# A change to a kernel

A Trainium2 kernel in raw Bass. Each change is traced through the code before it is run; then its result is given, and at the end why.

## The inputs

From the reference program:

~~~python
D_MODEL = 1024
BATCH = 1
SEQ = 512
DEPTH = 2
CHUNK = 64
MEM_LEN = 256
EPS = 1e-6
NEG_INF = -1e30
A_Q_HEADS = 8
A_KV_HEADS = 2
A_HEAD_DIM = 64
A_WINDOW = 128
A_WIN_CHUNKS = A_WINDOW // CHUNK
A_WIDTH = A_Q_HEADS * A_HEAD_DIM
B_HEADS = 4
B_KEY_DIM = 128
B_VAL_DIM = 128
B_WIDTH = B_HEADS * B_VAL_DIM
ROT_BASE = 10000.0
C_WIDTH = D_MODEL
C_CONV = 3
X_HEADS = 4
X_HEAD_DIM = D_MODEL // X_HEADS
EVEN_SPLITS = (A_WIDTH,
               A_KV_HEADS * A_HEAD_DIM,
               A_KV_HEADS * A_HEAD_DIM,
               A_WIDTH,
               B_HEADS * B_KEY_DIM,
               B_HEADS * B_KEY_DIM,
               B_WIDTH,
               B_WIDTH)
EVEN_IN = sum(EVEN_SPLITS)
EVEN_SPLIT_POINTS = tuple(int(p) for p in np.cumsum(EVEN_SPLITS)[:-1])
MIX_WIDTH = A_WIDTH + B_WIDTH
ODD_IN = 4 * C_WIDTH
N_EVEN = (DEPTH + 1) // 2
N_ODD = DEPTH // 2
DEPTH_2 = 1
POOL_WINDOWS = (2, 4, 8, 16)
POOL_GROUPS = 4
POOL_GROUP_DIM = D_MODEL // 8
MLA_HEADS = 8
def setup_inputs(seed=0):
    out = dict(first_inputs(seed))
    for name, value in second_inputs(seed + 1).items():
        if name != "x":
            out[name + "_2"] = value
    return out
def setup_inputs(seed=0):
    import zlib
    import numpy as np
    out = dict(_drawn_inputs(seed))
    spreads = {}
    factors = {'e_norm': 3.01,
     'e_sink': 64.0,
     'o_norm': 2.917,
     'o_conv_b': 3.846,
     'c_norm': 8.0,
     'c_mem_norm': 8.0,
     'gate_b_2': 6.28,
     'q_norm_g_2': 5.214,
     'kv_norm_g_2': 5.827,
     'mem_norm_g_2': 8.0,
     'b_router_group_2': 64.0,
     'b_router_expert_2': 31.384,
     'pool_scale_2': 8.0,
     'ffn_norm_g_2': 4.813}
    for name, (base, spread) in spreads.items():
        noise = np.random.default_rng([zlib.crc32(name.encode()), seed]).standard_normal(out[name].shape)
        drawn = base * np.exp(spread * noise) if base else spread * noise
        out[name] = __import__('jax').numpy.asarray(drawn.astype(out[name].dtype))
    for name, factor in factors.items():
        out[name] = (out[name] * factor).astype(out[name].dtype)
    return out
~~~

## The kernel

This version passes the check below. Parts that the changes do not touch are left out, as marked.

~~~python
from contextlib import ExitStack
import numpy as np
import concourse.bass as bass
from concourse import mybir
F32 = mybir.dt.float32
F32R = mybir.dt.float32r
I32 = mybir.dt.int32
ALU = mybir.AluOpType
ACT = mybir.ActivationFunctionType
AX = mybir.AxisListType
P = 128
T = 512
TT = T // P
D = 1024
KT = D // P
# ... lines 16 to 21 left out
BANKS = 4
EXPERTS, GROUPS, FFN = 32, 4, 256
EPG = EXPERTS // GROUPS
SLOTS = 64
PAIRS = EXPERTS // 2
QUADS = EXPERTS // 4
# ... lines 28 to 55 left out
UNIT0, ACC0, RELEASE = {}, {}, []
_u = _a = _used = 0
for _name, _n, _accs, _ends in STREAM:
    UNIT0[_name], ACC0[_name] = _u, _a
# ... lines 60 to 85 left out
def build(nc, stream, x_in, mem_in, mem2_in, vectors, tables, decay, window, causal, pool_edge, positions, ident_in,
          router_w, router_b, iota_in, slot_in, before_in, w_gu, w_dn, out):
    ctx = ExitStack()
    with ctx:
        def sb(name, shape, dt=F32):
            return ctx.enter_context(nc.sbuf_tensor(name, shape, dt))
        def sem(name):
            return ctx.enter_context(nc.semaphore(name))
# ... lines 94 to 100 stand in the diff
        arena = sb("arena", [P, 11264])
        sumsq = sb("sumsq", [P, T])
        RB = sb("RB", [P, T])
        RBm = sb("RBm", [P, MEM])
        sq = sb("sq", [P, 2, T])
        ident = sb("ident", [P, P])
        ones = sb("ones", [P, P])
        vec = sb("vec", [P, N_VECTORS])
        root = sb("root", [P, 4])
        rc = sb("rc", [P, 4])
# ... lines 111 to 124 left out
        def early(name, shape, dt=F32):
            return before_experts.enter_context(nc.sbuf_tensor(name, shape, dt))
        w_ring = early("w_ring", [P, RING, D])
# ... lines 128 to 136 stand in the diff
        S = ps("S", [P, 2, T])
        TR = ps("TR", [P, T])
        O = ps("O", [P, T])
        def V(name, j):
            return vec[:, VECTORS[name][0] + j:VECTORS[name][0] + j + 1]
        def A(lo, *shape):
            n = int(np.prod(shape))
            v = arena[:, lo:lo + n]
            if len(shape) == 2:
                v = v.rearrange("p (a b) -> p a b", a=shape[0])
            return v
# ... lines 148 to 155 left out
        full = sem("acc_full")
        evac = sem("acc_evacuated")
# ... lines 158 to 162 left out
        col_root = sem("norm_root")
        diag = sem("norm_diag")
        bc_full = sem("norm_bc")
        rb_ready = sem("norm_ready")
        gate_done = sem("gate_done")
        y_ready = sem("y_ready")
# ... lines 169 to 176 left out
        o_full = sem("o_full")
# ... lines 178 to 180 left out
        sd_full = sem("decay_scores")
# ... lines 182 to 187 stand in the diff
        mem_land = [sem(f"mem_landed{i}") for i in range(3)]
# ... lines 189 to 194 left out
        fm_mid = sem("second_sum_scaled")
# ... lines 196 to 209 stand in the diff
        m_ready = sem("assigned_ready")
        rk_full = sem("rank_full")
        flag = sem("overflow_known")
        ex_gu = [[sem(f"expert_gu{p}{e}") for e in range(2)] for p in range(2)]
        ex_dn = [[sem(f"expert_down{p}{e}") for e in range(2)] for p in range(2)]
        sel_done = sem("select_ready")
        wsel_done = sem("weighted_ready")
        ws_ready = sem("slot_weight_ready")
        slots_up = sem("slots_moved")
        ga_full = sem("gathered")
# ... lines 220 to 232 left out
        x_add = sem("moe_added")
        moe_end = sem("moe_end")
        fin = sem("final_tiles")
        stored = sem("out_stored")
# ... lines 237 to 246 stand in the diff
        n = 0
# ... lines 248 to 250 left out
        YL = {}
# ... lines 252 to 255 left out
        SU = {}
# ... lines 257 to 260 left out
        GB = {}
# ... lines 262 to 270 left out
        swaP, swaPT = A(6144, 2, T), A(7168, 2, T)
        decayT = A(1024, 4, T)
        retSD = A(6144, 4, T)
        ret_root, ret_rinv = A(3072, T), A(3584, T)
        e_gs, e_y32, e_gl = A(8192, 2, T), A(9216, 2, T), A(10240, 2, T)
# ... lines 276 to 301 left out
        r_b, r_iota = A(288, 36), A(324, 32)
# ... lines 303 to 308 stand in the diff
        dn_w = [[[A(8192 + j * D, D) for j in range(2)], [ex_rings[:, 4096 + j * D:4096 + (j + 1) * D] for j in range(2)]],
                [[ex_rings[:, 6144 + j * D:6144 + (j + 1) * D] for j in range(2)],
                 [ex_rings[:, 8192:8192 + D], sq[:, :, :].rearrange("p a b -> p (a b)")]]]
        rank, wc = A(10240, 4, EXPERTS), A(10368, 4, EXPERTS)
        slot_id = A(10496, P)
        before = A(10624, P)
        wslot = A(10752, 2)
        count_max, overflow = A(10756, 1), A(10757, 1).bitcast(I32)
        counts = A(10760, EXPERTS)
        tok_hi = xa_hi[:, :, :].rearrange("p (t a) c -> p t (a c)", t=TT)
        tok_lo = xa_lo[:, :, :].rearrange("p (t a) c -> p t (a c)", t=TT)
        sel = yb_hi[:, 0:4, :].rearrange("p a b -> p (a b)")[:, 0:TT * 2 * P].rearrange("p (t s) -> p t s", t=TT)
        wsel = U[:, 6:8, :].rearrange("p a b -> p (a b)").rearrange("p (t s) -> p t s", t=TT)
# ... lines 322 to 334 left out
        def prob(probs, u, lo, hi):
            return probs[:, at(u), lo:hi] if at(u) < 2 else sq[:, at(u) - 2, lo:hi]
# ... lines 337 to 343 stand in the diff
            return (O[:, :], G[:, 0, :], TR[:, :], O[:, :])[j]
# ... lines 345 to 414 left out
        def _(act):
# ... lines 416 to 426 left out
            def unit_done(name, i):
                highs_through(UNIT0[name] + i + RING)
            def norm_tile(name, f, src, gain, dst, ready):
                i, base, sbase, n, w, split = NB[name]
                act.wait_ge(*ready)
# ... lines 432 to 438 stand in the diff
            def norm_root(name, width):
                i, _, _, n, w, _ = NB[name]
                act.wait_ge(col_full, i + 1)
                nc.scalar.activation(root[:, 0:w // P], O[:, 0:w // P], ACT.Sqrt, bias=eps[:, :],
                                     scale=1.0 / width).then_inc(col_root, 1)
# ... lines 444 to 461 left out
            def high_of(ready, src, dst):
                act.wait_ge(*ready)
                nc.scalar.activation(dst, src, ACT.Copy).then_inc(y_high, 1)
# ... lines 465 to 482 left out
            for u in range(3):
# ... lines 484 to 491 stand in the diff
                if u == 14:
# ... lines 493 to 498 stand in the diff
                act.wait_ge(rsum, h + 1)
                nc.scalar.activation(ret_root, ret_sums(h), ACT.Sqrt, bias=eps[:, :], scale=1.0 / P).then_inc(rroot, 1)
            def ret_high(h):
                high_of((y_ready, YB["ret"] + h + 1), e_y32[:, h % 2, :], yb_hi[:, 4 + h, :])
# ... lines 503 to 516 stand in the diff
                for f in range(KT):
                    norm_tile(name, f, raw[:, f, :], V(gain, f), mem_hi[:, f, :], (landed_sem, 16))
# ... lines 519 to 523 left out
            def residual(stage, norm, gain, split=True):
                for f in range(KT):
                    unit_done(stage, f)
                    norm_tile(norm, f, X[:, f, :], V(gain, f) if gain else None, xa_hi[:, f, :],
                              (evac, ACC0[stage] + f + 1))
# ... lines 529 to 658 left out
            act.dma_start(rw, router_w).then_inc(rt_land, 16)
            act.dma_start(r_b, router_b).then_inc(rt_land, 16)
            act.dma_start(r_iota, iota_in).then_inc(rt_land, 16)
            act.wait_ge(full, ACC0["g_mem"] + 16)
            for f in range(KT):
# ... lines 664 to 681 stand in the diff
                    nc.scalar.activation(xg[:, 2 * b:2 * b + 2, :], G[:, b, :].rearrange("p (a b) -> p a b", b=2 * P),
                                         ACT.Copy).then_inc(xg_a, 1)
# ... lines 684 to 711 left out
            def squares(again, added):
                base = NB["f2"][1] + again * KT
                for f in range(KT):
                    act.wait_ge(x_add, added + f + 1)
                    if f < 2:
                        act.wait_ge(ssq, base)
                    else:
                        act.wait_ge(ssq, base + f - 1)
                    if f == 0:
                        act.wait_ge(bc_full, NB["f2"][0])
                    nc.scalar.activation(sq[:, f % 2, :], X[:, f, :], ACT.Square).then_inc(xsq, 1)
            act.wait_ge(flag, 1)
            more = act.value_load(overflow[0:1, 0:1])
# ... lines 725 to 732 left out
        def _(dve):
# ... lines 734 to 736 left out
            def note(ins):
                ins.then_inc(dve_order, 1)
                state["n"] += 1
            def settle():
                dve.wait_ge(dve_order, state["n"])
            def do(ins):
                note(ins)
                settle()
            def norm_tile(name, f, src, gain, hi, lo):
                i, base, sbase, n, w, split = NB[name]
                if split:
                    dve.wait_ge(xhi, sbase + f + 1)
                    nc.vector.scalar_tensor_tensor(lo, src, gain, hi, ALU.mult, ALU.subtract).then_inc(xlo, 1)
                dve.wait_ge(xsq, base + f + 1)
                if f == 0:
                    if i:
                        dve.wait_ge(col_full, i)
                    nc.vector.tensor_copy(sumsq[:, 0:w], sq[:, (base + f) % 2, 0:w]).then_inc(ssq, 1)
                else:
                    dve.wait_ge(ssq, base + f)
                    nc.vector.tensor_tensor(sumsq[:, 0:w], sumsq[:, 0:w], sq[:, (base + f) % 2, 0:w],
                                            ALU.add).then_inc(ssq, 1)
            def norm_cols(name, dst):
                i, _, _, n, w, _ = NB[name]
                dve.wait_ge(col_root, i + 1)
                do(nc.vector.reciprocal(dst[:, 0:w // P], root[:, 0:w // P]))
                for t in range(w // P):
                    ins = nc.vector.tensor_scalar(sq[:, 0, t * P:(t + 1) * P], ident[:, :], dst[:, t:t + 1], None,
                                                  ALU.mult)
                    if t < w // P - 1:
# ... lines 767 to 773 stand in the diff
            def norm_end(name, cols, bc):
                norm_cols(name, cols)
                norm_bc(name, bc)
            def take(a):
                dve.wait_ge(full, a + 1)
            def scaled(a, dst, by, w=T):
                take(a)
                nc.vector.tensor_tensor(dst, G[:, a % BANKS, 0:w], by, ALU.mult).then_inc(evac, 1)
# ... lines 782 to 879 left out
            def swa_low(j):
# ... lines 881 to 928 stand in the diff
                for f in range(KT):
                    norm_tile(name, f, raw[:, f, :], V(gain, f), mem_hi[:, f, :], mem_lo[:, f, :])
            def residual(stage, norm, gain, beside=None, also=None):
# ... lines 932 to 1199 left out
            branch("g_mem", GB["mem"], last=True)
# ... lines 1201 to 1212 stand in the diff
                                                    ALU.mult, ALU.add))
            settle()
            lg, le = r_lg[:, :, 0:GROUPS], r_lg[:, :, GROUPS:36]
            def spread(v, n):
                return v.unsqueeze(2).broadcast_to([P, TT, n])
# ... lines 1218 to 1248 stand in the diff
            earlier = r_t[7]
            note(nc.vector.memset(earlier[:, 0, :], 0.0))
# ... lines 1251 to 1289 stand in the diff
                    nc.vector.tensor_copy(xg[:, 2 * b:2 * b + 2, :], G[:, b, :].rearrange("p (a b) -> p a b", b=2 * P)
                                          ).then_inc(xg_d, 1)
            def add(it, first, last):
                for f in range(first, last):
                    dve.wait_ge(sc_full, it * KT + (f + 1))
                    dve.wait_ge(x_add, it * KT + (f + 1))
# ... lines 1296 to 1305 left out
            def quad(it, r, before=True, more=True):
# ... lines 1307 to 1310 left out
                def results(p):
                    for c in range(2 * p, 2 * p + 2):
                        dve.wait_ge(ys_h, it * 4 + (c + 1))
                        nc.vector.scalar_tensor_tensor(ys_lo[:, c, :], G[:, c, :], wslot[:, p:p + 1],
                                                       ys_hi[:, c, :], ALU.mult, ALU.subtract).then_inc(ys_l, 1)
# ... lines 1316 to 1318 left out
                for p in range(2):
                    dve.wait_ge(st_full, it * 2 + (p + 1))
# ... lines 1321 to 1327 stand in the diff
                results(1)
                add(it, 0, 2)
                if more:
                    gathered(it + 1)
# ... lines 1332 to 1338 stand in the diff
                    quad(r + first, r)
# ... lines 1340 to 1364 left out
        def _(pe):
            pe.wait_ge(consts, 2)
            def mm(*args, **kw):
                return nc.tensor.matmul(*args, **kw)
            def three(out_ap, n, cols, hi, lo, first, last, weights_move=False):
                wh, wl = hi_ring[:, n % RING, cols], lo_ring[:, n % RING, cols]
                for i, (w, x) in enumerate(((wh, hi), (wh, lo), (wl, hi))):
                    a, b = (x, w) if weights_move else (w, x)
                    ins = mm(out_ap, a, b, start=first and i == 0, stop=last and i == 2)
                return ins
            def bank_free(a):
                if a >= BANKS:
                    pe.wait_ge(evac, a - BANKS + 1)
            def unit_ready(n):
                pe.wait_ge(low, n + 1)
            def tile(name, i, hi, lo, w=T, acc=None, k0=0, k=KT, part=0, ready=None):
                n = UNIT0[name] + i
                a = ACC0[name] + i if acc is None else acc
                unit_ready(n)
                bank_free(a)
                for kk in range(k):
                    if ready:
                        pe.wait_ge(*ready(kk))
                    b = part * k + kk
                    ins = three(G[:, a % BANKS, 0:w], n, slice(b * P, (b + 1) * P), hi[:, k0 + kk, 0:w],
                                lo[:, k0 + kk, 0:w], kk == 0, kk == k - 1)
                ins.then_inc(full, 1)
            def first_two(name, hi, lo, ready, cut, bank_ready=None):
                for ks in (range(cut), range(cut, KT)):
                    for i in range(2):
# ... lines 1395 to 1400 left out
                        for kk in ks:
                            pe.wait_ge(*ready(kk))
                            ins = three(G[:, a % BANKS, :], n, slice(kk * P, (kk + 1) * P), hi[:, kk, :],
# ... lines 1404 to 1409 stand in the diff
                    bank_free(a + t)
# ... lines 1411 to 1424 left out
            def norm_cols(name):
                i, base, _, n, w, _ = NB[name]
                pe.wait_ge(ssq, base + n)
                for t in range(w // P):
# ... lines 1429 to 1435 stand in the diff
                norm_cols(name)
# ... lines 1437 to 1440 left out
            def transposed(u, probs, blocks):
                pe.wait_ge(s_norm, u + 1)
                if u >= 1:
                    pe.wait_ge(pt_ready, u)
                for b in range(blocks):
                    ins = nc.tensor.transpose(TR[:, b * P:(b + 1) * P], prob(probs, u, b * P, (b + 1) * P),
                                              ident[:, :])
                ins.then_inc(t_full, 1)
# ... lines 1449 to 1482 left out
            def swa_values(u):
# ... lines 1484 to 1488 left out
                for h in range(2):
                    for kt in kts:
                        b = h * len(kts) + kt
                        ins = mm(O[:, t * P:(t + 1) * P], av[:, max(0, t - 1) + kt, h, :],
# ... lines 1493 to 1508 stand in the diff
                w = T - jt * P
                if m >= 2:
                    pe.wait_ge(sd_ready, m - 1)
# ... lines 1512 to 1530 stand in the diff
                    ins = mm(ret_o(h)[:, jt * P:T], bv[:, jt, h * P:(h + 1) * P], retSD[:, m % 4, 0:T - jt * P],
                             start=jt == 0, stop=jt == TT - 1)
                    if jt == TT - 1:
# ... lines 1534 to 1544 stand in the diff
                    if beside and f == 3:
# ... lines 1546 to 1708 left out
            for u in range(8):
# ... lines 1710 to 1713 left out
                if t == TT - 1:
                    pe.wait_ge(pt_ready, base + u + 1)
                    for h in range(2):
# ... lines 1717 to 1722 left out
                        ins.then_inc(o_full, 1)
            pe.wait_ge(o_free, 24 + 2)
            branch("g_mem", 0, lambda kk: (o_free, 24 + kk + 1))
            def router(kk):
                pe.wait_ge(rt_in, kk + 1)
# ... lines 1728 to 1767 stand in the diff
                            ins = mm(G[:, f // 2, (f % 2) * 2 * P:(f % 2 + 1) * 2 * P],
                                     part[:, t, f * P:(f + 1) * P], sel[:, t, :],
                                     start=t == 0 and i == 0, stop=t == TT - 1 and i == 1)
                    if f % 2 == 1:
                        ins.then_inc(ga_full, 1)
# ... lines 1773 to 1808 left out
            def quad(it, before=True, more=True):
# ... lines 1810 to 1834 left out
# ... lines 1835 to 1847 stand in the diff
# ... lines 1848 to 1861 left out
    aq, ak, av, ag, bq, bk, bv, bg = split(i["e_w_in"][0], (512, 128, 128, 512, 512, 512, 512, 512))
# ... lines 1863 to 1870 left out
    w_out = i["e_w_out"][0]
# ... lines 1872 to 1886 left out
    for half in range(2):
# ... lines 1888 to 1952 left out
def kernel(**inputs):
# ... lines 1954 to 1959 left out
    router = np.concatenate([i["w_router_group_2"][0], i["w_router_expert_2"][0]], axis=1)
# ... lines 1961 to 1978 left out
    args = [nc.dram_tensor(f"in_{k}_dram", v.shape, mybir.dt.from_np(v.dtype), kind="ExternalInput").ap() for k, v in arrays.items()]
# ... lines 1980 to 1988 left out
~~~

## The check

Each version is built for the chip and then run in the instruction-level simulator with its race detector on. The run must end, and the outputs must be finite and agree with the reference within bounds. A version can fail by a data race, a semaphore race, a deadlock, NaN or inf, wrong values, a read of memory that it has not written, or a refusal by the build. The simulator fills memory that was never written with NaN and refuses most reads of bytes that still belong to an earlier tile.

## Change 1, to the kernel above

~~~diff
--- before.py
+++ after.py
@@ -94,7 +94,6 @@
         X = sb("X", [P, KT, T])
         xa_hi = sb("xa_hi", [P, KT, T], F32R)
         xa_lo = sb("xa_lo", [P, KT, T], F32R)
-        yb_hi = sb("yb_hi", [P, KT, T], F32R)
         cm_hi = sb("cm_hi", [P, 5 * T], F32R)
         cm_lo = sb("cm_lo", [P, 5 * T], F32R)
         U = sb("U", [P, KT, T])
@@ -128,9 +127,11 @@
         hi_ring = early("hi_ring", [P, RING, D], F32R)
         lo_ring = early("lo_ring", [P, RING, D], F32R)
         yb_lo = early("yb_lo", [P, KT, T], F32R)
+        yb_hi = early("yb_hi", [P, KT, T], F32R)
         before_experts.close()
         ex_rings = sb("ex_rings", [P, 3 * RING * D])
         ex_low = sb("ex_low", [P, KT * T])
+        ex_raw = sb("ex_raw", [P, TT, D])
         def ps(name, shape):
             return ctx.enter_context(nc.psum_tensor(name, shape, F32))
         G = ps("G", [P, BANKS, T])
@@ -182,6 +183,7 @@
         rsq = sem("ret_square")
         rsum = sem("ret_sum")
         rroot = sem("ret_root")
+        gated = sem("ret_gated")
         vec_land = sem("vectors_landed")
         boot = sem("boot_loads")
         x_land = [sem(f"x_landed{f}") for f in range(KT)]
@@ -196,14 +198,15 @@
         rope_f = sem("rope_arg")
         rope_s = sem("rope_sine")
         rt_land = sem("router_landed")
-        h2_ready = sem("h2_ready")
+        rc_known = sem("ffn_norm_known")
+        tr_full = sem("rows_transposed")
+        raw_up = sem("rows_copied")
         rt_in = sem("router_input")
         rt_sum = sem("router_products")
         rt_copy = sem("router_copied")
         rt_full = sem("router_full")
         rt_d = sem("router_arg")
         rt_e = sem("router_exp")
-        tm_full = sem("by_token_full")
         tm_hi = sem("by_token_high")
         tm_lo = sem("by_token_low")
         rk_land = sem("rank_tables_landed")
@@ -237,10 +240,11 @@
         NORMS = [("e", KT, T, KT), ("m0", KT, MEM, KT), ("c0", KT, T, KT), ("o", KT, T, KT), ("m1", KT, MEM, KT),
                  ("c1", KT, T, KT), ("fm", 2 * KT, T, KT), ("kvd", 2, T, 2), ("qd", 3, T, 3),
                  ("m2", KT, MEM, KT), ("ffn", KT, T, 0), ("f2", KT, T, 0)]
-        NB = {}
+        NB, BC = {}, {}
         tiles = splits = 0
         for i, (name, n, w, split) in enumerate(NORMS):
             NB[name] = (i, tiles, splits, n, w, split)
+            BC[name] = i - (1 if name == "f2" else 0)
             tiles += n
             splits += split
         YB = {}
@@ -303,6 +307,7 @@
         r_lg = A(356, 4, 36)
         r_t = [A(512 + 128 * i, 4, 32) for i in range(8)]
         r_s = [A(1536 + 4 * i, 4) for i in range(16)]
+        r_iota64 = A(1600, 32)
         r_by_expert = A(2048, T)
         gu_w = [[A(4096, KT, 512), ex_low[:, :].rearrange("p (k n) -> p k n", k=KT)],
                 [A(0, KT, 512), ex_rings[:, 0:KT * 512].rearrange("p (k n) -> p k n", k=KT)]]
@@ -337,7 +342,7 @@
         def ret_o(h):
             return O[:, :] if h % 2 == 0 else TR[:, :]
         def ret_sums(h):
-            return G[:, (ACC0["e_bg"] + h + 2) % BANKS, :]
+            return G[:, 2 if h < 3 else 1, :]
         def x_o(j):
             return (O[:, :], G[:, 0, :], G[:, 1, :], O[:, :], TR[:, :], G[:, 0, :], G[:, 1, :], O[:, :])[j]
         def x2_o(j):
@@ -432,7 +437,7 @@
                 if base + f >= 2:
                     act.wait_ge(ssq, base + f - 1)
                 if f == 0 and i > 0:
-                    act.wait_ge(bc_full, i)
+                    act.wait_ge(bc_full, BC[name])
                 nc.scalar.activation(sq[:, (base + f) % 2, 0:w], src, ACT.Square).then_inc(xsq, 1)
                 if split:
                     nc.scalar.activation(dst, src, ACT.Identity, scale=gain).then_inc(xhi, 1)
@@ -484,8 +489,6 @@
                 swa_exp(u)
             for u in range(16):
                 j, t = divmod(u, TT)
-                if t == 0 and j:
-                    high_of((y_ready, YB["swa"] + j), e_y32[:, (j - 1) % 2, :], yb_hi[:, j - 1, :])
                 swa_copy(u)
                 if u + 3 < 16:
                     swa_exp(u + 3)
@@ -493,6 +496,9 @@
                     act.dma_start(decayT, decay).then_inc(decay_land, 16)
                 if t == 0:
                     unit_done("e_ag", j)
+                if t == 1 and j:
+                    high_of((y_ready, YB["swa"] + j), e_y32[:, (j - 1) % 2, :], yb_hi[:, j - 1, :])
+                if t == 2:
                     gate(ACC0["e_ag"] + j, GB["ag"] + j, e_gl, e_gs, ACT.Silu)
             high_of((y_ready, YB["swa"] + 4), e_y32[:, 1, :], yb_hi[:, 3, :])
             def ret_finish(h):
@@ -503,14 +509,15 @@
             for h in range(4):
                 unit_done("e_bg", h)
                 gate(ACC0["e_bg"] + h, GB["bg"] + h, e_gl, e_gs, ACT.Silu)
+                if h > 1:
+                    ret_high(h - 2)
                 if h:
                     ret_finish(h - 1)
                 act.wait_ge(o_full, 4 + h + 1)
                 if h == 3:
                     act.dma_start(Umem, mem_in).then_inc(mem_land[0], 16)
                 nc.scalar.activation(sq[:, 0, :], ret_o(h), ACT.Square).then_inc(rsq, 1)
-                if h:
-                    ret_high(h - 1)
+            ret_high(2)
             ret_finish(3)
             ret_high(3)
             def mem_norm(name, raw, landed_sem, gain, beside):
@@ -664,18 +671,27 @@
                 high_of((y_ready, YB["merged"] + f + 1), U[:, f, :], xa_hi[:, f, :])
             act.dma_start(slot_id, slot_in).then_inc(rk_land, 16)
             act.dma_start(before, before_in).then_inc(rk_land, 16)
-            residual("w_out", "ffn", None)
+            def raw_rows(f):
+                act.wait_ge(tr_full, f + 1)
+                src = (O[:, :], TR[:, :])[f % 2].rearrange("p (t n) -> p t n", t=TT)
+                nc.scalar.activation(ex_raw[:, :, f * P:(f + 1) * P], src, ACT.Copy).then_inc(raw_up, 1)
+            for f in range(KT):
+                unit_done("w_out", f)
+                norm_tile("ffn", f, X[:, f, :], None, None, (evac, ACC0["w_out"] + f + 1))
+                if f:
+                    raw_rows(f - 1)
             act.wait_ge(rt_sum, 1)
             nc.scalar.activation(r_by_expert[0:36, :], S[0:36, 1, :], ACT.Copy).then_inc(rt_copy, 1)
             norm_root("ffn", D)
+            raw_rows(KT - 1)
+            act.wait_ge(raw_up, KT)
+            act.wait_ge(rc_known, 1)
+            for t in range(TT):
+                nc.scalar.activation(tok_hi[:, t, :], ex_raw[:, t, :], ACT.Copy, scale=rc[:, t:t + 1]).then_inc(tm_hi, 1)
             act.wait_ge(rt_d, 1)
             nc.scalar.activation(r_t[0][:, :, 0:4], r_t[0][:, :, 0:4], ACT.Exp).then_inc(rt_e, 1)
             act.wait_ge(rt_d, 2)
             nc.scalar.activation(r_s[9], r_s[8], ACT.Exp).then_inc(rt_e, 1)
-            for i in range(2 * TT):
-                act.wait_ge(tm_full, i + 1)
-                t, c = divmod(i, 2)
-                nc.scalar.activation(tok_hi[:, t, c * T:(c + 1) * T], G[:, i % BANKS, :], ACT.Copy).then_inc(tm_hi, 1)
             def gathered(it):
                 for b in range(2):
                     act.wait_ge(ga_full, it * 4 + (b + 1))
@@ -767,7 +783,7 @@
                         note(ins)
                 ins.then_inc(diag, 1)
             def norm_bc(name, dst):
-                i, _, _, n, w, _ = NB[name]
+                i, w = BC[name], NB[name][4]
                 dve.wait_ge(bc_full, i + 1)
                 nc.vector.tensor_copy(dst[:, 0:w], TR[:, 0:w]).then_inc(rb_ready, 1)
                 dve.wait_ge(rb_ready, i + 1)
@@ -881,48 +897,61 @@
                 low_of(e_y32[:, j % 2, :], yb_hi[:, j, :], yb_lo[:, j, :], y_low)
             for u in range(3):
                 swa_max(u)
+            def swa_y(j):
+                g = GB["ag"] + j
+                dve.wait_ge(gate_done, g + 1)
+                dve.wait_ge(o_full, j + 1)
+                nc.vector.tensor_tensor(e_y32[:, j % 2, :], O[:, :], e_gs[:, g % 2, :], ALU.mult).then_inc(y_ready, 1)
             for u in range(16):
                 j, t = divmod(u, TT)
                 normalise(u, 2, P if t == 0 else 2 * P, swaP, sink=True)
+                if t == 0 and j:
+                    swa_y(j - 1)
                 if u + 3 < 16:
                     swa_max(u + 3)
-                g = GB["ag"] + j
                 if t == 0:
-                    scaled(ACC0["e_ag"] + j, e_gl[:, g % 2, :], RB[:, :])
-                    if j:
-                        swa_low(j - 1)
-                if t == TT - 1:
-                    dve.wait_ge(gate_done, g + 1)
-                    dve.wait_ge(o_full, j + 1)
-                    nc.vector.tensor_tensor(e_y32[:, j % 2, :], O[:, :], e_gs[:, g % 2, :],
-                                            ALU.mult).then_inc(y_ready, 1)
+                    scaled(ACC0["e_ag"] + j, e_gl[:, (GB["ag"] + j) % 2, :], RB[:, :])
+                if t == 2 and j:
+                    swa_low(j - 1)
+            swa_y(3)
             swa_low(3)
             dve.wait_ge(decay_land, 16)
+            def ret_gate(h):
+                g = GB["bg"] + h
+                dve.wait_ge(gate_done, g + 1)
+                dve.wait_ge(rsq, h + 1)
+                nc.vector.tensor_tensor(e_y32[:, h % 2, :], ret_o(h), e_gs[:, g % 2, :], ALU.mult).then_inc(gated, 1)
+            def ret_inverse(h, half):
+                r = slice(half * (T // 2), (half + 1) * (T // 2))
+                dve.wait_ge(rroot, h + 1)
+                note(nc.vector.reciprocal(ret_rinv[:, r], ret_root[:, r]))
             def ret_y(h):
-                g = GB["bg"] + h
-                dve.wait_ge(rroot, h + 1)
-                do(nc.vector.reciprocal(ret_rinv, ret_root))
-                do(nc.vector.tensor_tensor(e_y32[:, h % 2, :], ret_o(h), ret_rinv, ALU.mult))
-                dve.wait_ge(gate_done, g + 1)
-                nc.vector.tensor_tensor(e_y32[:, h % 2, :], e_y32[:, h % 2, :], e_gs[:, g % 2, :],
-                                        ALU.mult).then_inc(y_ready, 1)
+                settle()
+                dve.wait_ge(gated, h + 1)
+                nc.vector.tensor_tensor(e_y32[:, h % 2, :], e_y32[:, h % 2, :], ret_rinv, ALU.mult).then_inc(y_ready, 1)
             def ret_low(h):
                 low_of(e_y32[:, h % 2, :], yb_hi[:, 4 + h, :], yb_lo[:, 4 + h, :], y_low)
-            n = 0
             for h in range(4):
                 g = GB["bg"] + h
                 scaled(ACC0["e_bg"] + h, e_gl[:, g % 2, :], RB[:, :])
                 for jt in range(TT):
-                    w = T - jt * P
+                    n, w = TT * h + jt, T - jt * P
                     dve.wait_ge(sd_full, n + 1)
                     nc.vector.tensor_tensor(retSD[:, n % 4, 0:w], S[:, n % 2, 0:w], decayT[:, h, 0:w],
                                             ALU.mult).then_inc(sd_ready, 1)
-                    n += 1
-                if h > 1:
-                    ret_low(h - 2)
-                if h:
-                    ret_y(h - 1)
+                    if jt == 0 and h:
+                        ret_gate(h - 1)
+                    if jt == 1 and h > 1:
+                        ret_y(h - 2)
+                    if jt == 2 and h > 1:
+                        ret_low(h - 2)
+                    if jt >= 2 and h:
+                        ret_inverse(h - 1, jt - 2)
+            ret_y(2)
+            ret_gate(3)
             ret_low(2)
+            for half in range(2):
+                ret_inverse(3, half)
             ret_y(3)
             ret_low(3)
             def mem_tiles(name, raw, gain):
@@ -1201,12 +1230,22 @@
             for f in range(KT):
                 low_of(U[:, f, :], xa_hi[:, f, :], xa_lo[:, f, :], y_low)
             dve.wait_ge(y_low, YL["merged"] + KT)
-            def router_input(f):
-                dve.wait_ge(evac, ACC0["w_out"] + f + 1)
+            for f in range(KT):
+                a = ACC0["w_out"] + f
+                take(a)
+                nc.vector.tensor_tensor(X[:, f, :], X[:, f, :], G[:, a % BANKS, :], ALU.add).then_inc(evac, 1)
+                dve.wait_ge(evac, a + 1)
                 nc.vector.tensor_scalar(U[:, f, :], X[:, f, :], V("ffn", f), None, ALU.mult).then_inc(rt_in, 1)
-            residual("w_out", "ffn", None, also=router_input)
-            norm_end("ffn", rc, RB)
-            dve.wait_ge(rt_land, 48)
+                norm_tile("ffn", f, X[:, f, :], None, None, None)
+                if f == 0:
+                    dve.wait_ge(rt_land, 48)
+                    note(nc.vector.tensor_scalar(r_iota64, r_iota, -64.0, None, ALU.add))
+                    nc.vector.memset(counts[:, 0:1], 0.0).then_inc(x_add, KT)
+            settle()
+            dve.wait_ge(x_add, KT)
+            dve.wait_ge(col_root, NB["ffn"][0] + 1)
+            nc.vector.reciprocal(rc[:, :], root[:, :]).then_inc(rc_known, 1)
+            dve.wait_ge(rc_known, 1)
             dve.wait_ge(rt_full, 1)
             for t in range(TT):
                 note(nc.vector.scalar_tensor_tensor(r_lg[:, t, :], S[:, 0, t * 36:(t + 1) * 36], rc[:, t:t + 1], r_b,
@@ -1218,31 +1257,28 @@
             def first_of(logits, top, n, scratch, index, onehot):
                 do(nc.vector.tensor_reduce(top, logits, AX.X, ALU.max))
                 do(nc.vector.tensor_tensor(scratch, logits, spread(top, n), ALU.is_equal))
-                do(nc.vector.tensor_scalar(scratch, scratch, -64.0, 64.0, ALU.mult, ALU.add))
-                iota = r_iota[:, 0:n].unsqueeze(1).broadcast_to([P, TT, n])
-                do(nc.vector.tensor_tensor(scratch, scratch, iota, ALU.add))
+                ids = [v[:, 0:n].unsqueeze(1).broadcast_to([P, TT, n]) for v in (r_iota, r_iota64)]
+                do(nc.vector.scalar_tensor_tensor(scratch, scratch, -64.0, ids[0], ALU.mult, ALU.add))
                 do(nc.vector.tensor_reduce(index, scratch, AX.X, ALU.min))
-                do(nc.vector.tensor_tensor(onehot, iota, spread(index, n), ALU.is_equal))
+                do(nc.vector.tensor_tensor(onehot, ids[1], spread(index, n), ALU.is_equal))
             goh = r_t[1][:, :, 0:GROUPS]
             first_of(lg, r_s[0], GROUPS, r_t[2][:, :, 0:GROUPS], r_s[1], goh)
-            nc.vector.tensor_tensor(r_t[0][:, :, 0:GROUPS], lg, spread(r_s[0], GROUPS), ALU.subtract).then_inc(rt_d, 1)
-            dve.wait_ge(rt_e, 1)
-            do(nc.vector.tensor_reduce(r_s[2], r_t[0][:, :, 0:GROUPS], AX.X, ALU.add))
-            do(nc.vector.reciprocal(r_s[3], r_s[2]))
             do(nc.vector.tensor_scalar(goh, goh, -NEG, NEG, ALU.mult, ALU.add))
-            for t in range(TT):
-                note(nc.vector.tensor_tensor(r_t[3][:, t, :].rearrange("p (g e) -> p g e", g=GROUPS),
-                                             le[:, t, :].rearrange("p (g e) -> p g e", g=GROUPS),
-                                             goh[:, t, :].unsqueeze(2).broadcast_to([P, GROUPS, EPG]), ALU.add))
-            settle()
+            do(nc.vector.tensor_tensor(r_t[3].rearrange("p t (g e) -> p t g e", g=GROUPS),
+                                       le.rearrange("p t (g e) -> p t g e", g=GROUPS),
+                                       goh.unsqueeze(3).broadcast_to([P, TT, GROUPS, EPG]), ALU.add))
             first_of(r_t[3], r_s[4], EXPERTS, r_t[2], r_s[5], r_t[4])
             do(nc.vector.scalar_tensor_tensor(r_t[3], r_t[4], 2 * NEG, r_t[3], ALU.mult, ALU.add))
             first_of(r_t[3], r_s[6], EXPERTS, r_t[2], r_s[7], r_t[5])
+            nc.vector.tensor_tensor(r_t[6], r_t[4], r_t[5], ALU.add).then_inc(m_ready, 1)
+            nc.vector.tensor_tensor(r_t[0][:, :, 0:GROUPS], lg, spread(r_s[0], GROUPS), ALU.subtract).then_inc(rt_d, 1)
             nc.vector.tensor_tensor(r_s[8], r_s[6], r_s[4], ALU.subtract).then_inc(rt_d, 1)
-            nc.vector.tensor_tensor(r_t[6], r_t[4], r_t[5], ALU.add).then_inc(m_ready, 1)
-            for f in range(KT):
-                nc.vector.tensor_tensor(U[:, f, :], U[:, f, :], RB[:, :], ALU.mult).then_inc(h2_ready, 1)
             dve.wait_ge(m_ready, 1)
+            def rows_low(t):
+                dve.wait_ge(tm_hi, t + 1)
+                nc.vector.scalar_tensor_tensor(tok_lo[:, t, :], ex_raw[:, t, :], rc[:, t:t + 1], tok_hi[:, t, :],
+                                               ALU.mult, ALU.subtract).then_inc(tm_lo, 1)
+            rows_low(0)
             dve.wait_ge(rk_full, 1)
             in_tile = S[:, 1, 0:P].rearrange("p (t e) -> p t e", t=TT)
             of_tile = S[:, 1, P:2 * P].rearrange("p (t e) -> p t e", t=TT)
@@ -1251,39 +1287,39 @@
             do(nc.vector.tensor_copy(earlier[:, 1, :], of_tile[:, 0, :]))
             do(nc.vector.tensor_tensor(earlier[:, 2, :], earlier[:, 1, :], of_tile[:, 1, :], ALU.add))
             do(nc.vector.tensor_tensor(earlier[:, 3, :], earlier[:, 2, :], of_tile[:, 2, :], ALU.add))
-            note(nc.vector.tensor_tensor(r_t[2][:, 0, :], earlier[:, 3, :], of_tile[:, 3, :], ALU.add))
             do(nc.vector.tensor_tensor(rank, in_tile, earlier, ALU.add))
             do(nc.vector.scalar_tensor_tensor(rank, rank, 1.0, r_t[6], ALU.add, ALU.mult))
-            note(nc.vector.tensor_scalar(rank, rank, -1.0, None, ALU.add))
-            do(nc.vector.tensor_reduce(count_max, r_t[2][:, 0, :], AX.X, ALU.max))
-            do(nc.vector.tensor_scalar(overflow, count_max, SLOTS + 0.5, None, ALU.is_gt))
+            do(nc.vector.tensor_scalar(rank, rank, -1.0, None, ALU.add))
+            dve.wait_ge(rk_land, 32)
+            def select_rows(it, r):
+                ids = slot_id[:, 0:SLOTS].unsqueeze(1).unsqueeze(1).broadcast_to([P, TT, 4, SLOTS])
+                places = rank[:, :, bass.ds(r * 4, 4)].unsqueeze(3).broadcast_to([P, TT, 4, SLOTS])
+                nc.vector.tensor_tensor(sel.rearrange("p t (e s) -> p t e s", e=4), places, ids,
+                                        ALU.is_equal).then_inc(sel_done, 1)
+            def select_weights(it, r):
+                dve.wait_ge(sel_done, it + 1)
+                weights = wc[:, :, bass.ds(r * 4, 4)].unsqueeze(3).broadcast_to([P, TT, 4, SLOTS])
+                nc.vector.tensor_tensor(wsel.rearrange("p t (e s) -> p t e s", e=4),
+                                        sel.bitcast(F32).rearrange("p t (e s) -> p t e s", e=4), weights,
+                                        ALU.mult).then_inc(wsel_done, 1)
+            dve.wait_ge(tm_lo, 1)
+            select_rows(0, 0)
+            for t in range(1, TT):
+                rows_low(t)
             dve.wait_ge(rt_e, 2)
+            do(nc.vector.tensor_reduce(r_s[2], r_t[0][:, :, 0:GROUPS], AX.X, ALU.add))
+            do(nc.vector.reciprocal(r_s[3], r_s[2]))
             do(nc.vector.tensor_scalar(r_s[10], r_s[9], 1.0, None, ALU.add))
             do(nc.vector.reciprocal(r_s[11], r_s[10]))
             do(nc.vector.tensor_tensor(r_s[12], r_s[11], r_s[3], ALU.mult))
             do(nc.vector.tensor_tensor(r_s[13], r_s[12], r_s[9], ALU.mult))
             do(nc.vector.tensor_tensor(r_t[4], r_t[4], spread(r_s[12], EXPERTS), ALU.mult))
             do(nc.vector.tensor_tensor(r_t[5], r_t[5], spread(r_s[13], EXPERTS), ALU.mult))
-            nc.vector.tensor_tensor(wc, r_t[4], r_t[5], ALU.add).then_inc(flag, 1)
+            do(nc.vector.tensor_tensor(wc, r_t[4], r_t[5], ALU.add))
+            do(nc.vector.tensor_tensor(r_t[2][:, 0, :], earlier[:, 3, :], of_tile[:, 3, :], ALU.add))
+            do(nc.vector.tensor_reduce(count_max, r_t[2][:, 0, :], AX.X, ALU.max))
+            nc.vector.tensor_scalar(overflow, count_max, SLOTS + 0.5, None, ALU.is_gt).then_inc(flag, 1)
             dve.wait_ge(flag, 1)
-            dve.wait_ge(rk_land, 32)
-            for i in range(2 * TT):
-                dve.wait_ge(tm_hi, i + 1)
-                t, c = divmod(i, 2)
-                nc.vector.tensor_tensor(tok_lo[:, t, c * T:(c + 1) * T], G[:, i % BANKS, :],
-                                        tok_hi[:, t, c * T:(c + 1) * T], ALU.subtract).then_inc(tm_lo, 1)
-            nc.vector.memset(counts[:, 0:1], 0.0).then_inc(x_add, KT)
-            dve.wait_ge(x_add, KT)
-            def select(it, r):
-                ids = slot_id[:, 0:SLOTS].unsqueeze(1).unsqueeze(1).broadcast_to([P, TT, 4, SLOTS])
-                places = rank[:, :, bass.ds(r * 4, 4)].unsqueeze(3).broadcast_to([P, TT, 4, SLOTS])
-                nc.vector.tensor_tensor(sel.rearrange("p t (e s) -> p t e s", e=4), places, ids,
-                                        ALU.is_equal).then_inc(sel_done, 1)
-                dve.wait_ge(sel_done, it + 1)
-                weights = wc[:, :, bass.ds(r * 4, 4)].unsqueeze(3).broadcast_to([P, TT, 4, SLOTS])
-                nc.vector.tensor_tensor(wsel.rearrange("p t (e s) -> p t e s", e=4),
-                                        sel.bitcast(F32).rearrange("p t (e s) -> p t e s", e=4), weights,
-                                        ALU.mult).then_inc(wsel_done, 1)
             def gathered(it):
                 for b in range(2, 4):
                     dve.wait_ge(ga_full, it * 4 + (b + 1))
@@ -1321,7 +1357,8 @@
                     nc.vector.tensor_scalar(sel_t[p], G[:, 2 + p, :], 0.0, None, ALU.is_gt).then_inc(st_ready, 1)
                     nc.vector.tensor_reduce(wslot[:, p:p + 1], G[:, 2 + p, :], AX.X, ALU.add).then_inc(ws_ready, 1)
                 if more:
-                    select(it + 1, r + 1)
+                    select_rows(it + 1, r + 1)
+                    select_weights(it + 1, r + 1)
                 hidden(1)
                 dve.wait_ge(ws_ready, it * 2 + 2)
                 results(0)
@@ -1332,7 +1369,9 @@
                 add(it, 2, 4)
             def round_of(rd):
                 first = rd * QUADS
-                select(first, 0)
+                if not isinstance(rd, int):
+                    select_rows(first, 0)
+                select_weights(first, 0)
                 gathered(first)
                 quad(first, 0, before=False)
                 with dve.Fori(1, QUADS - 1) as r:
@@ -1404,6 +1443,16 @@
                                         lo[:, kk, :], kk == 0, kk == KT - 1)
                         if ks[-1] == KT - 1:
                             ins.then_inc(full, 1)
+            def piece(name, i, hi, lo, ks):
+                n, a = UNIT0[name] + i, ACC0[name] + i
+                if ks[0] == 0:
+                    unit_ready(n)
+                    bank_free(a)
+                for kk in ks:
+                    ins = three(G[:, a % BANKS, :], n, slice(kk * P, (kk + 1) * P), hi[:, kk, :], lo[:, kk, :],
+                                kk == 0, kk == KT - 1)
+                if ks[-1] == KT - 1:
+                    ins.then_inc(full, 1)
             def wide(name, units, tiles, hi, lo, k0=0, k=KT):
                 a = ACC0[name]
                 for t in range(tiles):
@@ -1429,7 +1478,7 @@
                     ins = mm(O[:, t:t + 1], sumsq[:, t * P:(t + 1) * P], ones[:, 0:1], start=True, stop=True)
                 ins.then_inc(col_full, 1)
             def norm_bc(name):
-                i, _, _, _, w, _ = NB[name]
+                i, w = BC[name], NB[name][4]
                 pe.wait_ge(diag, i + 1)
                 mm(TR[:, 0:w], ones[:, :], sq[:, 0, 0:w], start=True, stop=True).then_inc(bc_full, 1)
             def norm(name):
@@ -1493,16 +1542,18 @@
                                  swaPT[:, u % 2, b * P:(b + 1) * P], start=b == 0, stop=b == 2 * len(kts) - 1)
                 if t == TT - 1:
                     ins.then_inc(o_full, 1)
-            pe.wait_ge(evac, ACC0["e_bv"] + 4)
             pe.wait_ge(rb_ready, 1)
             for u in range(4):
+                pe.wait_ge(evac, ACC0["e_bv"] + u + 1)
                 swa_scores(u)
+            tile("e_ag", 0, xa_hi, xa_lo)
             for u in range(16):
-                if u % TT == 0:
-                    tile("e_ag", u // TT, xa_hi, xa_lo)
-                transposed(u, swaP, 2 if u % TT == 0 else 4)
+                j, t = divmod(u, TT)
+                transposed(u, swaP, 2 if t == 0 else 4)
                 if u + 4 < 16:
                     swa_scores(u + 4)
+                gates, i = ("e_ag", j + 1) if j < 3 else ("e_bg", 0)
+                piece(gates, i, xa_hi, xa_lo, range(2 * t, 2 * t + 2))
                 swa_values(u)
             def ret_scores(m):
                 h, jt = divmod(m, TT)
@@ -1512,19 +1563,19 @@
                 mm(S[:, m % 2, 0:w], bk[:, h, jt * P:(jt + 1) * P], bq[:, h, jt * P:T], start=True,
                    stop=True).then_inc(sd_full, 1)
             def ret_sum(h):
-                bank_free(ACC0["e_bg"] + h + 2)
+                pe.wait_ge(evac, ACC0["e_bg"] + (1 if h < 3 else 4))
+                if 0 < h < 3:
+                    pe.wait_ge(rroot, h)
                 pe.wait_ge(rsq, h + 1)
                 mm(ret_sums(h), ones[:, :], sq[:, 0, :], start=True, stop=True).then_inc(rsum, 1)
             pe.wait_ge(s_exp, 16)
             ret_scores(0)
             ret_scores(1)
             for h in range(4):
-                if h > 1:
-                    pe.wait_ge(rroot, h - 1)
-                tile("e_bg", h, xa_hi, xa_lo)
-                if h:
-                    ret_sum(h - 1)
-                pe.wait_ge(y_ready, (4, 4, 5, 6)[h])
+                if h < 2:
+                    pe.wait_ge(y_ready, 4)
+                else:
+                    pe.wait_ge(gated, h - 1)
                 for jt in range(TT):
                     m = 4 * h + jt
                     pe.wait_ge(sd_ready, m + 1)
@@ -1534,11 +1585,17 @@
                         ins.then_inc(o_full, 1)
                     if m + 2 < 16:
                         ret_scores(m + 2)
+                    if h < 3:
+                        piece("e_bg", h + 1, xa_hi, xa_lo, range(2 * jt, 2 * jt + 2))
+                    if jt == 0 and h:
+                        ret_sum(h - 1)
             ret_sum(3)
             def project(stage, hi, lo, base, sems, cut, beside=None):
                 first_two(stage, hi, lo, lambda kk: (sems, base + kk + 1), cut,
-                          (lambda i: (rroot, i + 3)) if stage == "e_out" else None)
+                          (lambda i: (rroot, 3)) if stage == "e_out" else None)
                 for f in range(2, KT):
+                    if stage == "e_out" and f == 3:
+                        pe.wait_ge(rroot, 4)
                     tile(stage, f, hi, lo)
                     if beside and f == 2:
                         norm_cols(beside)
@@ -1728,40 +1785,52 @@
                 ins = mm(S[0:36, 1, :], rw[:, kk, :], U[:, kk, :], start=kk == 0, stop=kk == KT - 1)
                 if kk == KT - 1:
                     ins.then_inc(rt_sum, 1)
+            def rows(f):
+                pe.wait_ge(rt_in, f + 1)
+                if f >= 2:
+                    pe.wait_ge(raw_up, f - 1)
+                for t in range(TT):
+                    ins = nc.tensor.transpose((O, TR)[f % 2][:, t * P:(t + 1) * P], U[:, f, t * P:(t + 1) * P],
+                                              ident[:, :])
+                ins.then_inc(tr_full, 1)
             pe.wait_ge(rt_land, 48)
             first_two("w_out", xa_hi, xa_lo, lambda kk: (y_low, YL["merged"] + kk + 1), KT - 1)
-            for f in range(2, KT):
-                tile("w_out", f, xa_hi, xa_lo)
-                router(f - 2)
-            router(KT - 2)
+            for f in range(KT):
+                if f > 1:
+                    tile("w_out", f, xa_hi, xa_lo)
+                if f:
+                    router(f - 1)
+                    rows(f - 1)
             router(KT - 1)
+            pe.wait_ge(raw_up, KT - 1)
             norm_cols("ffn")
             pe.wait_ge(rt_copy, 1)
             for t in range(TT):
                 ins = nc.tensor.transpose(S[:, 0, t * 36:(t + 1) * 36], r_by_expert[0:36, t * P:(t + 1) * P],
                                           ident[0:36, 0:36])
             ins.then_inc(rt_full, 1)
-            norm_bc("ffn")
+            rows(KT - 1)
             pe.wait_ge(m_ready, 1)
             pe.wait_ge(rk_land, 32)
             assigned = r_t[6].rearrange("p t e -> p (t e)")
             mm(S[:, 1, 0:P], before, assigned, start=True, stop=True)
             mm(S[:, 1, P:2 * P], ones[:, :], assigned, start=True, stop=True).then_inc(rk_full, 1)
-            for i in range(2 * TT):
-                t, c = divmod(i, 2)
-                if i >= BANKS:
-                    pe.wait_ge(tm_lo, i - BANKS + 1)
-                for q in range(4):
-                    pe.wait_ge(h2_ready, 4 * c + q + 1)
-                    ins = nc.tensor.transpose(G[:, i % BANKS, q * P:(q + 1) * P], U[:, 4 * c + q, t * P:(t + 1) * P],
-                                              ident[:, :])
-                ins.then_inc(tm_full, 1)
-            pe.wait_ge(tm_lo, 2 * TT)
-            pe.wait_ge(flag, 1)
-            def gather(it, half, first=False):
+            def gather_first():
+                pe.wait_ge(sel_done, 1)
+                for i, (part, ready) in enumerate(((tok_hi, tm_hi), (tok_lo, tm_lo))):
+                    pe.wait_ge(ready, TT)
+                    for f in range(KT):
+                        for t in range(TT):
+                            ins = mm(G[:, f // 2, (f % 2) * 2 * P:(f % 2 + 1) * 2 * P],
+                                     part[:, t, f * P:(f + 1) * P], sel[:, t, :],
+                                     start=i == 0 and t == 0 and f % 2 == 0,
+                                     stop=i == 1 and t == TT - 1 and f % 2 == 1)
+                        if i == 1 and f % 2 == 1:
+                            ins.then_inc(ga_full, 1)
+            def gather(it, half):
                 pe.wait_ge(sel_done, it + 1)
                 for f in range(4 * half, 4 * half + 4):
-                    if f % 2 == 0 and not first:
+                    if f % 2 == 0:
                         pe.wait_ge(ys_l, it * 4 + (f // 2 - 3))
                     for t in range(TT):
                         for i, part in enumerate((tok_hi, tok_lo)):
@@ -1835,13 +1904,16 @@
                 scatter(it, 2, 4)
             def round_of(rd):
                 first = rd * QUADS
-                for half in range(2):
-                    gather(first, half, first=isinstance(rd, int))
+                if not isinstance(rd, int):
+                    for half in range(2):
+                        gather(first, half)
                 quad(first, before=False)
                 with pe.Fori(1, QUADS - 1) as r:
                     quad(r + first)
                 quad(first + (QUADS - 1), more=False)
                 scatter(first + (QUADS - 1), 4, KT)
+            gather_first()
+            pe.wait_ge(flag, 1)
             more_rounds = pe.value_load(overflow[0:1, 0:1])
             round_of(0)
             with pe.If(more_rounds > 0):
~~~

### Trace

1. Hunks in order.
 - `yb_hi` moves into the early scope, and `ex_raw [P,TT,D]` is added after it closes.
 - Semaphores `gated`, `rc_known`, `tr_full`, `raw_up` are added; `h2_ready` and `tm_full` are removed.
 - A table `BC` is added, and `r_iota64` at arena 1600.
 - `ret_sums` uses banks 2 and 1.
 - ACT: `norm_tile` waits on `BC`; the sliding-window and retention order changes; `raw_rows` and a scaled `tok_hi` are added.
 - DVE: `norm_bc` uses `BC`; `swa_y`, `ret_gate`, `ret_inverse`; the ffn norm stops at `rc`; the router is rewritten; `select` is split in two.
 - PE: `piece`, `norm_bc` by `BC`, a new `ret_sum`, `rows`, `gather_first`; `norm_bc("ffn")` is gone.

2. Space. Early tiles are three of RING*D, then `yb_lo` (4096 words), then `yb_hi` (4096 words). The late tiles are `ex_rings` 3*RING*D, `ex_low` 4096, `ex_raw` 4096. So `ex_raw` lies on `yb_hi` exactly, with no growth. Does `raw_rows` overwrite `yb_hi` while it is read? ACT passed `act.wait_ge(full, ACC0["g_mem"] + 16)` before merging, so the g_mem products are finished. Closed by that wait.

3. `sel` is the first 1024 columns of `yb_hi`, which is `ex_raw[:, 0, :]`. Does `select_rows(0, 0)` destroy row tile 0 too soon? Its readers are ACT's `tok_hi[:, 0, :]` (tm_hi 1) and `rows_low(0)` (tm_lo 1). `rows_low(0)` waits for `tm_hi` 1, and `dve.wait_ge(tm_lo, 1)` stands before the write. Tiles 1 to 3 lie beyond column 1024. Closed.

4. Sliding window. `swa_y(j-1)` runs after `normalise(4j)`. From DVE, PE needs only that normalise for `transposed(4j)`, and gate j-1 was issued at ACT unit 4(j-1)+2. `piece("e_ag", j+1)` covers kk 0,1 / 2,3 / 4,5 / 6,7 and increments `full` once at the end. No cycle appears in the printed lines.

5. Retention. With h=2: PE `ret_o(2)` is O and waits for `gated` 1, the read of `ret_o(0)`; h=3 waits for 2. Is `ret_root` overwritten before `ret_inverse` reads it? `ret_finish(1)` stands after `ret_high(0)`, which needs the y_ready of `ret_y(0)`, which settles both halves of the inverse. `ret_finish(3)` stands after `ret_high(2)` likewise. `ret_rinv` is rewritten only after `ret_low(h-2)`, behind the finished `ret_y(h-2)`.

6. Banks for the sums: 2 for h<3, with a wait for `evac` ACC0+1, and 1 for h=3, with ACC0+4. These fit `ACC0["e_bg"] % 4 == 2`: tiles use 2,3,0,1 and e_out starts at 2, where `(rroot, 3)` guards, and its third index reaches bank 1, where `rroot` 4 guards. The deciding STREAM lines are left out; the waits form one consistent placement.

7. Rows. PE `rows(f)` alternates O and TR and waits `raw_up` f-1. For f=2 that is 1, the copy of row 0 out of O. `norm_cols("ffn")` writes O after `raw_up` 7, so row 6 has left O. `rows(7)` uses TR, whose row 5 copy is `raw_up` 6, covered by 7. ACT at f copies f-1, which PE issues after tile f. Closed.

8. `gather_first`: each bank gets `start` only at even f, t=0, i=0. The odd f half finds bits clear and overwrites, then accumulates. The Trainium skill's PSUM page describes this idiom of one clearing matmul per bank with disjoint columns. The `stop` falls on the last product, and `ga_full` rises once per bank to 4. Values hold.

9. Router arithmetic: the scratch becomes iota - 64*onehot; its minimum is index-64; comparison with `r_iota64` gives the same one-hot. `r_iota64` starts at 1600, where `r_s[15]` ends (1596+4). It is settled before use. Closed.

10. Now the `bc_full` count. NORMS indices: e 0, m0 1, c0 2, o 3, m1 4, c1 5, fm 6, kvd 7, qd 8, m2 9, ffn 10, f2 11. Each norm's broadcast increments `bc_full` once. Formerly ffn's broadcast brought it to 11. The change removes PE's `norm_bc("ffn")` and DVE's `norm_end("ffn", rc, RB)`. After m2 the count is 10, and `BC["ffn"]` = 10 and `BC["f2"]` = 10 agree: f2's own broadcast is the eleventh.

11. Do all waits on `bc_full` follow the new numbering? ACT `norm_tile` uses `BC[name]`, and DVE's and PE's `norm_bc` use it. The f2 tiles do not use ACT's `norm_tile`; they use `squares`. Its printed, untouched lines are `if f == 0: act.wait_ge(bc_full, NB["f2"][0])`. `NB["f2"][0]` is still the enumeration index i = 11, since the diff leaves `NB[name] = (i, ...)` alone.

12. Could something bring `bc_full` to 11 before that wait? The eleventh increment is PE's `norm_bc("f2")`, which waits `diag` 11. With ffn's diagonal gone, `diag` stands at 10 until DVE's `norm_cols("f2")`. That waits `col_root` 12, from ACT `norm_root`, which waits `col_full` 12, from PE `norm_cols`, which waits `ssq` base+8. Those sums wait on `xsq` from the squares that ACT has not issued. The chain is squares → bc_full 11 → diag 11 → col_root → ssq → xsq → squares. With 10 present and 11 asked, no order of execution frees it. A later `again` repeats the same first wait, so it gives no way out.

13. Was the wait satisfiable before? Yes: 11 earlier broadcasts existed, and f2's was the twelfth. So the mismatch is new. Other f2 counts stand: `col_full` still gets ffn's increment through `norm_cols("ffn")`, and `col_root` through `norm_root`.

14. Weighing: the riskiest aliasing, `ex_raw` under `sel`, closes at `tm_lo` 1, and the retention reuse closes through `y_ready`. The `bc_full` wait in `squares` is certain on every schedule. ACT is forecast to stop at the first final square, PE and DVE to wait behind it, and the run not to end.

Verdict before the run: it deadlocks (chance of passing: 3 in 100).

### Result

The version deadlocked.

~~~text
DeadlockException: Deadlock detected!
simulate(): machine quiescent with 14 timeline(s) still parked — deadlock:
  Core 0: DVE waits for ACT, ACT waits for PE, PE waits for DVE.
  The program has branches, so an instruction said to be still to come may never run.
  Core 0: DVE is stuck at I-5405 (EventSemaphore, just before kernel.py:1338): norm_square (Sem109) is 85 and must be >= 86. ACT I-2535 (Activation, kernel.py:738) would add 1, but ACT is stuck at it; 15 more instructions would add to it.
  Core 0: ACT is stuck at I-2535 (Activation, kernel.py:738): norm_bc (Sem115) is 10 and must be >= 11. PE I-14099 (Matmult, kernel.py:1407) would add 1, but comes 570 instructions after I-13315, where PE is stuck.
  Core 0: PE is stuck at I-13315 (Matmult, kernel.py:1407): moe_added (Sem200) is 69 and must be >= 70. DVE I-5409 (TensorTensor, kernel.py:1332) would add 1, but comes 3 instructions after I-5405, where DVE is stuck; 26 more instructions would add to it.
  Core 0: PL is stuck at I-14114 (
~~~

## Trying a fix

Steps 10 to 12 found this fault. ACT's activation waits for `norm_bc` 11, the value of `NB["f2"][0]` in `squares`, while it stands at 10; DVE then lacks `norm_square` 86 and PE lacks `moe_added` 70. The wait needs `BC["f2"]`, the count after the dropped ffn broadcast.

~~~diff
--- before.py
+++ after.py
@@ -735,5 +735,5 @@
                         act.wait_ge(ssq, base + f - 1)
                     if f == 0:
-                        act.wait_ge(bc_full, NB["f2"][0])
+                        act.wait_ge(bc_full, BC["f2"])
                     nc.scalar.activation(sq[:, f % 2, :], X[:, f, :], ACT.Square).then_inc(xsq, 1)
             act.wait_ge(flag, 1)
~~~

`BC["f2"]` is 10, already reached by the m2 broadcast, so the first final square can issue, DVE gets its 86th square and PE its 70th add. The earlier broadcast that read `sq` is still covered by the wait. No count or space total changes. What remains is a left-out wait in the final norm that still uses the old broadcast numbering, or wrong values that the deadlock hid; the printed users of `bc_full` and `diag` all fit, so a pass is likely. Chance of passing: 86 in 100.

The patched version passed the check.

The run confirms that 10 is the right count and that the rest of change 1 passes; it was not run on a chip. The patch cures the fault and gives up no overlap and no part of the change. No other printed wait needs mending. The forecast's "PE its 70th add" is wrong: 70 is a count of `moe_added`, and `memset(counts[:, 0:1], 0.0).then_inc(x_add, KT)` supplies 8 of it, so that count is the 62nd add.

## Why change 1 failed

A wait whose only remaining increments depend on it cannot pass; the rule comes from the code and the message. Before the change, ffn's broadcast supplied the eleventh increment, so the list index was also the right count. A chip would hang too, because the Trainium skill's hang page lists an unsatisfiable set of semaphore waits as a cause of kernel hangs. That was not run.

The trace in hindsight. The forecast was right, and steps 10 to 12 decided it. The message closes the circle earlier than step 12 did: PE is stuck on `moe_added`, 570 instructions before the broadcast, and the links through `diag`, `col_root` and `ssq` come from the code alone. Step 6 rested on left-out STREAM lines for `ACC0["e_bg"] % 4 == 2`, and step 2 on left-out lines for the last readers of `yb_hi`. The patched version differs from the failing one only in the blamed line, so its pass found no fault at either place, nor in `ex_raw` under `sel`, the retention reuse or `gather_first`, as far as the simulator checks them; a chip run is not shown.

To carry over. When a change drops one increment of a counted semaphore and renumbers its waits through a new table, check every wait on that semaphore, also in untouched helper functions, for the old index, and count the increments that come before each.
